# A change to a kernel

A Trainium2 kernel in Tile. Each change is traced through the code before it is run; then its result is given, and at the end why.

## The inputs

From the reference program:

~~~python
D_MODEL = 1024
BATCH = 1
SEQ = 512
DEPTH = 2
GRID_W = 64
CTX_LEN = 256
N_MIXERS = 2
N_DN_LAYERS = (DEPTH + N_MIXERS - 1) // N_MIXERS
N_DA_LAYERS = DEPTH // N_MIXERS
DN_HEADS = 8
DN_DK = 128
DN_DV = 128
DN_CONV = 5
DN_CHUNK = 64
DA_HEADS = 8
DA_DIM = 64
DA_QBLOCK = 128
ROPE_BASE = 10000.0
FFN_HIDDEN = -(-(8 * D_MODEL) // (3 * 256)) * 256
DEEPNORM_ALPHA = (2.0 * DEPTH) ** 0.25
DEEPNORM_BETA = (8.0 * DEPTH) ** -0.25
LN_EPS = 1e-5
RMS_EPS = 1e-6
N_MEM = 256
HEAD_DIM = 64
SWA_HEADS = 8
SWA_KV_HEADS = 2
SWA_GROUP = SWA_HEADS // SWA_KV_HEADS
WINDOW = 128
SB_HEADS = 8
SB_BLOCK = 128
HGRN_HEAD_DIM = 128
HGRN_HEADS = D_MODEL // HGRN_HEAD_DIM
HGRN_CHUNK = 32
XA_HEADS = 4
XA_HEAD_DIM = D_MODEL // XA_HEADS
D_FF = 128 * ((8 * D_MODEL // 3 + 127) // 128)
CONV_WIDTH = 3
ROPE_THETA = 10000.0
EPS = 1e-6
N_EVEN = (DEPTH + 1) // 2
N_ODD = DEPTH // 2
SWA_Q_W = SWA_HEADS * HEAD_DIM
SWA_KV_W = SWA_KV_HEADS * HEAD_DIM
SB_W = SB_HEADS * HEAD_DIM
def setup_inputs(seed=0):
    out = dict(first_inputs(seed))
    for name, value in second_inputs(seed + 1).items():
        if name != "x":
            out[name + "_2"] = value
    return out
def setup_inputs(seed=0):
    import zlib
    import numpy as np
    out = dict(_drawn_inputs(seed))
    spreads = {}
    factors = {'ada_b': 3.438,
     'dn_norm_g': 8.0,
     'da_lambda': 8.0,
     'da_subln_g': 8.0,
     'norm_cross_2': 8.0,
     'norm_mem_2': 8.0,
     'swa_q_norm_2': 8.0,
     'swa_k_norm_2': 8.0,
     'swa_sinks_2': 31.64,
     'hgrn_o_norm_2': 6.224,
     'xa_q_norm_2': 8.0,
     'xa_k_norm_2': 8.0,
     'norm_ffn_2': 3.683,
     'ffn_conv_b_2': 3.87}
    for name, (base, spread) in spreads.items():
        noise = np.random.default_rng([zlib.crc32(name.encode()), seed]).standard_normal(out[name].shape)
        drawn = base * np.exp(spread * noise) if base else spread * noise
        out[name] = jnp.asarray(drawn.astype(out[name].dtype))
    for name, factor in factors.items():
        out[name] = (out[name] * factor).astype(out[name].dtype)
    return out
~~~

## The kernel

This version passes the check below. Parts that the changes do not touch are left out, as marked.

~~~python
import itertools
import math
import contextlib
from contextlib import ExitStack
import numpy as np
import concourse.bass as bass
import concourse.tile as tile
from concourse import mybir
from concourse.masks import make_identity
from concourse._compat import with_exitstack
F32 = mybir.dt.float32
F32R = mybir.dt.float32r
# ... lines 13 to 18 left out
P = 128
D = 1024
NK = D // P
SEQ = 512
CTX = 256
TOK = SEQ + CTX
NT = SEQ // P
NTA = TOK // P
# ... lines 27 to 33 left out
MUL, ADD, SUB, MAX = ALU.mult, ALU.add, ALU.subtract, ALU.max
class Kernel:
# ... lines 36 to 58 left out
    def pool(self, name, bufs=1, space=None, side=None):
# ... lines 60 to 112 left out
    def open_w(self, raw, hi, unit, side):
        return unit, self.pool("wraw", raw, side=side), self.pool("whi", hi, side=side), self.pool("wlo", hi, side=side)
    def use_w(self, w):
        self.unit, self.wr, self.wh, self.wl = w
# ... lines 117 to 132 left out
    def mm(self, out, lhsT, rhs, start=True, stop=True):
        self.nc.tensor.matmul(out, lhsT=lhsT, rhs=rhs, start=start, stop=stop)
# ... lines 135 to 154 left out
    def split(self, hi, lo, src, hi_eng):
        hi_eng.copy(hi, src) if hi_eng is self.nc.scalar else hi_eng.tensor_copy(hi, src)
        self.nc.vector.tensor_tensor(out=lo, in0=src, in1=hi.bitcast(F32), op=SUB)
    def weights(self, src, a, mul=None):
        nc = self.nc
        raw = self.t(self.wr, [P, self.unit], "wr")
        hi = self.t(self.wh, [P, self.unit], "wh", F32R)
        lo = self.t(self.wl, [P, self.unit], "wl", F32R)
        nc.sync.dma_start(out=raw.rearrange("p (a b) -> p a b", a=a), in_=src)
        if mul is not None:
            nc.vector.tensor_tensor(out=raw, in0=raw, in1=mul, op=MUL)
        nc.scalar.copy(hi, raw)
        nc.vector.tensor_tensor(out=lo, in0=raw, in1=hi.bitcast(F32), op=SUB)
# ... lines 168 to 182 left out
    def ws_tile(self, ps, wk, j, segs, kts=range(NK)):
        for kt in kts:
            h, l = (a[:, j * P:(j + 1) * P] for a in wk(kt))
            for q, (w_, x_) in enumerate(((h, 0), (h, 1), (l, 0))):
                for p, seg in zip(ps, segs):
                    self.mm(p, w_, seg[x_](kt), start=(kt == 0 and q == 0), stop=(kt == NK - 1 and q == 2))
# ... lines 189 to 211 left out
    def ts_pair_steps(self, wk, hh, hl, t, out):
        ps = self.bank("g").rearrange("p (t n) -> p t n", t=2)
        out.append(ps)
        for a in range(2):
            if a:
                yield
            ts = slice((t + a) * P, (t + a + 1) * P)
            self.ts_tile(ps[:, a, :], wk, range(NK), lambda k: hh[k][:, ts], lambda k: hl[k][:, ts], n=256)
    def ts_tile(self, ps, wk, kts, xh, xl, c0=0, n=512):
        kts = list(kts)
        for kt in kts:
            hi, lo = wk(kt)
            for q, (x_, w_) in enumerate(((xh, hi), (xl, hi), (xh, lo))):
                self.mm(ps[:, 0:n], x_(kt), w_[:, c0:c0 + n],
# ... lines 226 to 236 left out
        ps = self.bank()
# ... lines 238 to 250 left out
    def raw_weights(self, src, a):
        if self.ada_own:
            raw = self.t(self.aw, [P, self.unit], "araw", bufs=self.ada_own)
        else:
            raw = self.t(self.stage, [P, self.unit], "araw", bufs=16)
        raw = raw.rearrange("p (a b) -> p a b", a=a)
        self.nc.sync.dma_start(out=raw, in_=src)
        return raw
    def ada_block(self, l, n, row):
        nc = self.nc
        w = self.i["ada_w"][l]
        ps = self.bank("a" if self.ada_own else "g")
        per = self.unit // 512
        for u in range(NK // per):
            r0 = u * per * P
            raw = self.raw_weights(w[r0:r0 + per * P, n * 512:(n + 1) * 512].rearrange("(a p) m -> p a m", p=P), per)
            for a in range(per):
                kt = per * u + a
                r = slice(32 * (kt % 4), 32 * (kt % 4) + 32)
                self.mm(ps[r, :], self.s4[:, kt, :], raw[:, a, :], start=(kt < 4), stop=(kt >= 4))
        nc.scalar.copy(row, ps)
    def ada_cols(self, l, sec):
        nc = self.nc
        dst = self.t(self.ap, [P, NK, 2], f"ada{sec}", bufs=2)
        for hf in range(2):
# ... lines 276 to 278 left out
            for q in range(4):
                self.mm(ps[:, 2 * q:2 * q + 2], row[:, q * P:(q + 1) * P], self.sel[:, 2:4])
# ... lines 281 to 284 left out
    def ada_bc_store(self, l, sec, dst):
        nc = self.nc
        for hf in range(2):
# ... lines 288 to 291 left out
            self.mm(ps[0:2, :], self.sel[:, 0:2], row)
# ... lines 293 to 323 left out
    def deltanet(self, xp, xT, scratch, zs, gts, later):
# ... lines 325 to 338 left out
        def modulated(sh, sc, ks):
            scs = sc[:, ks[0]:ks[0] + 4, :]
            nc.vector.tensor_scalar(out=scs, in0=scs, scalar1=1.0, scalar2=None, op0=ADD)
            for k in ks:
                for v, c in enumerate((slice(0, SEQ), slice(SEQ, TOK))):
# ... lines 344 to 347 left out
                    eng.tensor_tensor(out=lo, in0=x, in1=hi.bitcast(F32), op=SUB)
# ... lines 349 to 363 left out
        one = lambda shape, tag, bufs=1, dt=F32: self.t(hp, shape, tag, dt, bufs)
# ... lines 365 to 396 left out
        ps = self.bank()
        for b, m in enumerate((self.le, self.ge, self.ones, self.ones, self.gt, self.lt)):
            h = 8 * (b % 2)
            self.mm(ps[:, b * 48:(b + 1) * 48], m, g[:, :, h:h + 8])
# ... lines 401 to 426 left out
        ps = {0: proj(0, first=first)}
        inv = self.dn_prepare(ps[0], one, g)
        ps[1] = proj(1, lambda n: fill(0, n))
# ... lines 430 to 455 left out
    def take(self, steps, n=None):
        for _ in itertools.islice(steps, n):
# ... lines 458 to 460 left out
    def dn_gate(self, half, w, hh, hl, onep, zs):
        nc = self.nc
        wk = self.ts_weights(w, 0, NK, 3072 + 256 * half, ncol=256)
        for t in range(0, NTA, 2):
# ... lines 465 to 467 left out
            for a in range(2):
                ts = slice((t + a) * P, (t + a + 1) * P)
                nc.sync.dma_start(out=zs[2 * half:2 * half + 2, :, ts].rearrange("h p d -> p h d"),
                                  in_=th[:, a, :].rearrange("p (h d) -> p h d", h=2))
    def dn_project(self, grp, w, segs, one, onep, conv_silu2, beta, eg, fill, first):
# ... lines 473 to 479 left out
        def sums(src, tag):
# ... lines 481 to 483 left out
            for a in range(3):
                o = self.dn_col(2 * a)
                self.mm(ps[32 * a:32 * a + 32, 0:256], self.ones[:, 0:32], sq[:, o:o + 256])
# ... lines 487 to 550 left out
    def dn_prepare(self, p, one, g):
# ... lines 552 to 555 left out
        for j, h in enumerate(heads):
# ... lines 557 to 563 left out
            for c0, c1 in ((0, NT), (NT, NTA)):
                n = (c1 - c0) * P
                ps = self.bank("i")
                for d in range(2):
                    self.mm(ps[:, 0:n], (self.gt, self.lt)[d], rE[d][:, c0:c1, :], start=(d == 0), stop=(d == 1))
                nc.scalar.activation(gam[:, c0:c1, :], ps[:, 0:n].rearrange("p (c f) -> p c f", f=P), AF.Exp)
            for c in range(0, NTA, 2):
                ps = self.bank("i").rearrange("p (c s f) -> p c s f", c=2, s=2)
                for cc in range(2):
                    o = self.dn_col(c + cc)
                    self.mm(ps[:, cc], qk[j][:, 0, o:o + P], qk[j][:, :, o:o + P])
                for d in range(2):
                    u = d * 12 + j * 6 + c
                    for cc in range(2):
                        nc.vector.scalar_tensor_tensor(out=Wt[:, u + cc, :], in0=ps[:, cc, 0, :],
                                                       scalar=sv[j][:, c + cc, d:d + 1], in1=gam[:, c + cc, :],
# ... lines 580 to 589 left out
    def dn_invert(self, Wt, one):
# ... lines 591 to 593 left out
        for b in range(4):
            r = slice(32 * b, 32 * b + 32)
# ... lines 596 to 603 left out
        for j in range(31):
# ... lines 605 to 609 left out
            nc.vector.tensor_tensor(out=T[:, j + 1:32, 0:k], in0=T[:, j + 1:32, 0:k], in1=tv, op=SUB)
# ... lines 611 to 616 left out
        for b in range(4):
            r = slice(32 * b, 32 * b + 32)
# ... lines 619 to 621 left out
        S = lambda b: slice(32 * b, 32 * b + 32)
        def rc(d, q):
            return (2 * q, 2 * q + 1) if d == 0 else (2 * q + 1, 2 * q)
        ps = self.bank("i")[:, 0:384].rearrange("p (u f) -> p u f", f=32)
        for u in range(12):
            for d in range(2):
                for q in range(2):
                    a, b = rc(d, q)
                    self.mm(ps[S(b), u, :], Wd_[d][S(a), u, S(b)], blkT[d][S(a), u, :])
        R = one([P, 12, 32], "invR")
        nc.scalar.activation(R, ps, AF.Copy, scale=-1.0)
        ps = self.bank("i")[:, 0:384].rearrange("p (u f) -> p u f", f=32)
        ps2 = self.bank("i")[:, 0:384].rearrange("p (u f) -> p u f", f=32)
        for u in range(12):
            for d in range(2):
                for q in range(2):
                    a, b = rc(d, q)
                    self.mm(ps[S(a), u, :], R[S(b), u, :], blk[d][S(b), u, :])
                    if q == d:
                        self.mm(ps2[S(b), u, :], blk[d][S(b), u, :], R[S(b), u, :])
# ... lines 642 to 653 left out
        H = (slice(0, 64), slice(64, 128))
        for j in range(2):
            ps = self.bank("i")[:, 0:384].rearrange("p (u f) -> p u f", f=64)
            for u in range(6):
                for d in range(2):
                    self.mm(ps[H[1 - d], u, :], Wd_[d][H[d], 6 * j + u, H[1 - d]], U64[H[d], 6 * j + u, :])
# ... lines 660 to 662 left out
            for u in range(6):
                for d in range(2):
                    self.mm(ps[H[d], u, :], R[H[1 - d], u, :], Wd_[d][H[1 - d], 6 * j + u, H[1 - d]])
            for d in range(2):
                nc.vector.tensor_copy(Wd_[d][H[d], 6 * j:6 * j + 6, H[1 - d]], ps[H[d]])
    def dn_scan(self, p, inv, eg, neg, one):
# ... lines 669 to 680 left out
        for st in range(NTA):
# ... lines 682 to 685 left out
            B = lambda n: slice(n * P, (n + 1) * P)
# ... lines 687 to 693 left out
            if st:
                pk, pq = self.bank(), self.bank()
                for n, j, d, c, u, e, o in info:
                    self.mm(pk[:, B(n)], qk[j][:, 0, o:o + P], state[n])
# ... lines 698 to 702 left out
                for n, j, d, c, u, e, o in info:
                    self.mm(pq[:, B(n)], qk[j][:, 1, o:o + P], state[n])
# ... lines 705 to 707 left out
            for n, j, d, c, u, e, o in info:
                self.mm(pv[:, B(n)], Wt[:, u, :], r[n])
# ... lines 710 to 716 left out
            if st < NTA - 1:
                pa = self.bank()
                for n, j, d, c, u, e, o in info:
                    self.mm(pa[:, B(n)], ktok[j][:, c, :], vd[n])
# ... lines 721 to 737 left out
            for n, j, d, c, u, e, o in info:
                self.mm(po[:, B(n)], qm[d][:, j, :], vs[n])
# ... lines 740 to 774 left out
        on = self.t(yp, [P, TOK], "on", bufs=2)
# ... lines 776 to 787 left out
    def scaled_split(self, hi, lo, ps, scale):
        nc = self.nc
        nc.scalar.activation(hi, ps, AF.Copy, scale=scale)
        nc.vector.scalar_tensor_tensor(out=lo, in0=ps, scalar=scale, in1=hi.bitcast(F32), op0=MUL, op1=SUB)
# ... lines 792 to 821 left out
    def proj_steps(self, w, xh, xl, k0, k1, tiles, evac, ncol=512):
        for c0 in range(0, D, ncol):
            wk = self.ts_weights(w, k0, k1 - k0, c0, ncol=ncol)
            for t in tiles:
                ts = slice(t * P, (t + 1) * P)
# ... lines 827 to 830 left out
    def proj_residual(self, w, xh, xl, k0, k1, tiles, evac, ncol=512):
# ... lines 832 to 849 left out
    def layernorm_affine(self, x, g, b, pool):
        nc = self.nc
        rs, mean = self.ln_stats(x, pool)
        nc.vector.scalar_tensor_tensor(out=x, in0=x, scalar=mean, in1=g, op0=SUB, op1=MUL)
# ... lines 854 to 858 left out
    def transpose_split(self, xt, hh, hl, t0, t1, sc, sh, pool, tag="s"):
        nc = self.nc
        n = (t1 - t0) * P
        for k in range(NK):
# ... lines 863 to 868 left out
            else:
# ... lines 870 to 876 left out
                nc.vector.tensor_tensor(out=lo, in0=tmp[:, 0:n], in1=hi.bitcast(F32), op=SUB)
    def fold_cols(self, tag, g, b, sc, sh):
        nc = self.nc
        s = self.t(self.ap, [P, NK, 2], tag + "s")
        t = self.t(self.ap, [P, NK, 2], tag + "t")
        gt, go = self.cols[g]
        bt, bo = self.cols[b]
        bc = lambda a, o: a[:, o:o + NK].unsqueeze(2).to_broadcast([P, NK, 2])
        nc.vector.tensor_scalar(out=sc, in0=sc, scalar1=1.0, scalar2=None, op0=ADD)
        nc.vector.tensor_tensor(out=s, in0=sc, in1=bc(gt, go), op=MUL)
        nc.vector.tensor_tensor(out=t, in0=sc, in1=bc(bt, bo), op=MUL)
        nc.vector.tensor_tensor(out=t, in0=t, in1=sh, op=ADD)
        return (lambda v: (lambda k: s[:, k, v:v + 1])), (lambda v: (lambda k: t[:, k, v:v + 1]))
    def new_h(self, name, n, side, nk=NK):
        p = self.pool(name, side=side)
        hh = [self.t(p, [P, n], f"{name}h{k}", F32R) for k in range(nk)]
        hl = [self.t(p, [P, n], f"{name}l{k}", F32R) for k in range(nk)]
        return p, hh, hl
    def ffn(self, ntok, emit_hidden, w_down, acc, sb, nring, sizes, add=False, before=None, final=None, mul=None,
            order=None):
        nc = self.nc
        tiles = range(ntok // P)
        def add_to(t, c0, ps, first):
            a = acc[t][:, c0:c0 + 512]
            if first:
                nc.scalar.copy(a, ps)
            else:
                nc.vector.tensor_tensor(out=a, in0=ps, in1=a, op=ADD)
        def down(kt, n, hi, lo, out):
            wk = self.ts_weights(w_down, kt, n, 0, ncol=1024, mul=mul)
            for t in (tiles if out is None or order is None else order):
                ts = slice(t * P, (t + 1) * P)
                for c0 in (0, 512):
                    ps = self.bank("g")
                    self.ts_tile(ps, wk, range(kt, kt + n), lambda k: hi[k - kt][:, ts], lambda k: lo[k - kt][:, ts], c0=c0)
                    if out is None:
                        add_to(t, c0, ps, kt == 0 and not add)
                    else:
                        out(t, c0, ps)
                yield t
        sizes = list(sizes)
        kt, late = 0, None
        hi, lo = [], []
        for k in range(0, NFF, 2):
            a = [self.t(sb, [P, ntok], "fh", F32R, nring) for _ in range(2)]
            b = [self.t(sb, [P, ntok], "fl", F32R, nring) for _ in range(2)]
            emit_hidden(k // 2, a, b)
            hi, lo = hi + a, lo + b
            if late is not None:
                for t in down(*late, None):
                    pass
                late = None
                if len(sizes) == 1 and before is not None:
                    before()
                    before = None
            n = sizes[0]
            if len(hi) >= n:
                late = (kt, n, hi[:n], lo[:n])
                kt, hi, lo = kt + n, hi[n:], lo[n:]
                sizes.pop(0)
        yield from down(*late, final)
    def diff_attention(self, hh, hl, yh, yl, sb, spare, later, after):
        nc, i = self.nc, self.i
        w = i["da_w_in"][0]
        li = 0.8 - 0.6 * math.exp(-0.3)
        one = lambda shape, tag, bufs=1, dt=F32: self.t(sb, shape, tag, dt, bufs)
        cos, sin = spare[0][:, 0:SEQ], spare[0][:, SEQ:2 * SEQ]
        kraw = spare[1][:, 0:TOK]
        nc.sync.dma_start(out=cos, in_=i["rope_cos"])
        nc.sync.dma_start(out=sin, in_=i["rope_sin"])
        lam = one([P, TOK], "p", 3)[:, 0:256].rearrange("p (a b) -> p a b", a=4)
        nc.sync.dma_start(out=lam, in_=i["da_lambda"].rearrange("o a b -> o (a b)").broadcast_to([P, 256])
                          .rearrange("p (a b) -> p a b", a=4))
        lp = one([P, TOK], "p", 3)[:, 0:128].rearrange("p (a b) -> p a b", a=2)
        nc.vector.tensor_tensor(out=lp, in0=lam[:, 0::2, :], in1=lam[:, 1::2, :], op=MUL)
        ls = one([P, 2], "ls")
        nc.vector.tensor_reduce(out=ls, in_=lp, axis=AX.X, op=ADD)
        nc.scalar.activation(ls, ls, AF.Exp)
        nlam = one([P, 1], "nlam")
        nc.vector.tensor_tensor(out=nlam, in0=ls[:, 1:2], in1=ls[:, 0:1], op=SUB)
        nc.vector.tensor_scalar(out=nlam, in0=nlam, scalar1=-li, scalar2=None, op0=ADD)
        gcol = one([P, 1], "gcol")
        nc.vector.tensor_scalar(out=gcol, in0=self.col("da_subln_g0"), scalar1=1.0 - li, scalar2=None, op0=MUL)
        swap = [(p + 16) % 32 for p in range(32)]
# ... lines 961 to 967 stand in the diff
            nc.vector.tensor_tensor(out=dst, in0=dst, in1=rot, op=ADD)
        def project(pr, out):
            q, kx, v = {}, {}, one([P, NTA, 256], "v", 2)
# ... lines 971 to 984 stand in the diff
                kx[j] = one([P, 2, TOK], "k", 3, F32R)
                for cc in range(2):
                    own, other = halves[cc], halves[1 - cc]
                    nc.scalar.copy(kx[j][own, cc, :], kraw[own])
                    nc.vector.tensor_tensor(out=kx[j][other, cc, :], in0=kraw[own], in1=kx[j][own, cc, :].bitcast(F32),
                                            op=SUB)
            keys = self.gemm_steps(w, D + 256 * pr, [[lat], [cx]], ev_k)
            queries = self.gemm_steps(w, 256 * pr, [[lat]], ev_q)
            def values(tiles):
                for t in tiles:
                    ps = []
                    yield from self.ts_pair_steps(wk, hh, hl, t, ps)
                    nc.scalar.copy(v[:, t:t + 2, :], ps[0])
                    yield
            if pr:
                yield next(keys)
                yield next(keys)
            with self.hp(100 if pr == 0 else 0):
                wk = self.ts_weights(w, 0, NK, 2 * D + 256 * pr, ncol=256)
                if pr == 0:
                    self.take(values((4,)))
            if pr:
                yield from values((0, 2, 4))
            yield from keys
            yield from queries
            if pr == 0:
                yield from values((0, 2))
        def attend(h, q, kx, v, work, steps):
            po = self.bank("o")
            r0 = one([P, NT], "r0", 2)
# ... lines 1015 to 1025 stand in the diff
                    nm = one([P, 1], "nm", 4)
                    nc.vector.tensor_reduce(out=nm, in_=s[cc][:, :, 0:384], axis=AX.XY, op=MAX, negate=True)
                    nc.vector.tensor_scalar(out=nm, in0=nm, scalar1=0.125, scalar2=None, op0=MUL)
                    p.append(one([P, TOK], "p", 3))
                    nc.scalar.activation(p[cc].rearrange("p (f k) -> p f k", f=2), s[cc][:, :, 0:384], AF.Exp,
                                         scale=0.125, bias=nm, accum_out=sm[:, cc:cc + 1])
                rt = one([P, 1], "rt", 3)
                nc.vector.reciprocal(rt, sm[:, 1:2])
                nc.vector.scalar_tensor_tensor(out=rt, in0=rt, scalar=sm[:, 0:1], in1=nlam, op0=MUL, op1=MUL)
                nc.vector.reciprocal(r0[:, t:t + 1], sm[:, 0:1])
                nc.vector.scalar_tensor_tensor(out=p[0], in0=p[1], scalar=rt, in1=p[0], op0=MUL, op1=ADD)
                aT = one([P, NTA, P], "aT", 2)
                for c0, c1 in ((0, 4), (4, 6)):
                    ps = self.bank("a")
                    for c in range(c0, c1):
                        self.tr(ps[:, (c - c0) * P:(c - c0 + 1) * P], p[0][:, c * P:(c + 1) * P])
                    pv = ps.rearrange("p (c q) -> p c q", q=P)[:, 0:c1 - c0, :]
                    nc.scalar.copy(aT[:, c0:c1, :], pv)
                for c in range(NTA):
                    self.mm(po[:, t * P:(t + 1) * P], aT[:, c, :], v[:, c, :], start=(c == 0), stop=(c == NTA - 1))
            self.take(work, next(steps, 0))
            if h == len(yh):
                y = one([P, 2, TOK], "k", 3, F32R)
                yh.append(y[:, 0, 0:SEQ])
                yl.append(y[:, 1, 0:SEQ])
            self.head_norm_out(po, NT, yh[h], yl[h], gcol, one, scale=r0, tag="a")
        out = []
        self.take(project(0, out))
        self.banks()
        for pr in range(4):
            q, kx, v = out[pr]
            work = project(pr + 1, out) if pr < 3 else after(spare[1], lambda: one([P, TOK], "p", 3)[:, 0:SEQ])
            for j in range(2):
                attend(2 * pr + j, q[j], kx[j], v[:, :, j * P:(j + 1) * P], work,
                       iter((self.da_fill if pr < 3 else self.da_last)[j]))
            self.take(work)
            if pr == 0:
                later()
        self.banks(g="gago", s="2")
    def head_norm_out(self, po, n, yh, yl, gcol, one, gate=None, scale=None, tag="g"):
        nc = self.nc
        o = one([P, n, P], "ho", 1)
        pv = po[:, 0:n * P].rearrange("p (t d) -> p t d", d=P)
        nc.vector.tensor_tensor(out=o, in0=pv, in1=gate if scale is None else scale.unsqueeze(2).to_broadcast([P, n, P]),
                                op=MUL)
        ms = one([P, n], "hms", 2)
        for t in range(n):
            sq = one([P, P], "hsq", 1)
            nc.scalar.activation(sq, pv[:, t, :], AF.Square, scale=1.0 if scale is None else scale[:, t:t + 1],
                                 accum_out=ms[:, t:t + 1])
        self.rsqrt(ms, ms, 1.0 / P, RMS_EPS)
        nc.vector.tensor_tensor(out=o, in0=o, in1=ms.unsqueeze(2).to_broadcast([P, n, P]), op=MUL)
        ps = self.bank(tag)
        for t in range(n):
            self.tr(ps[:, t * P:(t + 1) * P], o[:, t, :])
        self.scaled_split(yh, yl, ps[:, 0:n * P], gcol)
    def residual_ln(self, x, t, c0, n, src, gt, tmp, alpha=ALPHA):
        nc = self.nc
        nc.vector.tensor_tensor(out=tmp[:, 0:n], in0=src, in1=gt[:, c0:c0 + n], op=MUL)
        xs = x[t][:, c0:c0 + n]
        nc.vector.scalar_tensor_tensor(out=xs, in0=xs, scalar=alpha, in1=tmp[:, 0:n], op0=MUL, op1=ADD)
    def residual_ends(self, x, acc, gt, pool):
        nc = self.nc
        def before():
            for t in range(len(acc)):
                for c0 in (0, 512):
                    self.residual_ln(x, t, c0, 512, acc[t][:, c0:c0 + 512], gt(t), self.t(pool, [P, 512], "rtmp", bufs=1))
        def final(t, c0, ps):
            tmp = self.t(pool, [P, 512], "rtmp2", bufs=2)
            nc.vector.tensor_tensor(out=tmp, in0=ps, in1=gt(t)[:, c0:c0 + 512], op=MUL)
            xs = x[t][:, c0:c0 + 512]
            nc.vector.tensor_tensor(out=xs, in0=xs, in1=tmp, op=ADD)
        return before, final
    def swiglu_hidden(self, l, segs, sb, ntok, halves=None):
        nc, i = self.nc, self.i
        wg, wu = i["ffn_w_gate"][l], i["ffn_w_up"][l]
        offs, o = [], 0
        for s in segs:
            offs.append((o, s[2]))
            o += s[2]
        groups = [[s] for s in segs]
        def emit(pair, hi, lo):
            sg = {}
            def ev_g(j, ps):
                sg[j] = self.t(sb, [P, ntok], "sg", bufs=2)
                for (o, n), p in zip(offs, ps):
                    nc.scalar.activation(sg[j][:, o:o + n], p[:, 0:n], AF.Silu)
            def ev_u(j, ps):
                for (o, n), p in zip(offs, ps):
                    s = sg[j][:, o:o + n]
                    nc.vector.tensor_tensor(out=s, in0=p[:, 0:n], in1=s, op=MUL)
                nc.scalar.copy(hi[j], sg[j])
                nc.vector.tensor_tensor(out=lo[j], in0=sg[j], in1=hi[j].bitcast(F32), op=SUB)
            if pair == 0 and halves:
                self.gemm_halves(((wg, 0, ev_g), (wu, 0, ev_u)), halves)
                return
            self.gemm_ws(wg, 256 * pair, groups, ev_g)
            self.gemm_ws(wu, 256 * pair, groups, ev_u)
        return emit
    def first_block(self):
        nc, i = self.nc, self.i
        self.ap = self.pool("ada", side="right")
        self.aw = self.pool("adaw", side="right")
        xp = self.pool("dn_x", side="right")
        self.stage = self.pool("stage", 2, side="right")
        self.ada_setup()
        self.load_cols()
        xT = self.load_transposed(i["x"][0], i["ctx"][0], xp)
        gts = self.t(self.dr, [4, 2, D], "gts")
        osc = self.t(self.dr, [8, P, TOK], "osc")
        zs = self.t(self.dr, [8, P, TOK], "zs")
        mod = {}
        def fold(name, l, s0, g, b):
            mod[name] = self.fold_cols(name, g, b, mod[l, s0 + 1], mod[l, s0])
        def cols(l, s, f=None):
            for n, mod[l, s] in enumerate(self.ada_cols(l, s)):
                if f and n:
# ... lines 1143 to 1146 left out
        steps = itertools.chain.from_iterable((
# ... lines 1148 to 1151 left out
        def prep(n=1):
            for _ in itertools.islice(steps, n):
# ... lines 1154 to 1190 left out
        before, final = self.residual_ends(x, acc, lambda t: gt1[t >= NT], gp)
# ... lines 1192 to 1220 left out
        def affine():
            for n, op, k in (("ln2_g", MUL, 3), ("ln2_b", ADD, 4)):
                for hf, (y, q) in enumerate(((yh, "h"), (yl, "l"))):
                    c = slice(hf * 512, (hf + 1) * 512)
# ... lines 1225 to 1304 left out
        one = lambda shape, tag, dt=F32: self.t(pool, shape, tag, dt)
# ... lines 1306 to 1338 left out
    def ab_mixer(self, hh, hl, yh, yl, sb, done_h, fill):
        nc, i = self.nc, self.i
        w = i["ab_w_in_2"][0]
        one = lambda shape, tag, bufs=1, dt=F32: self.t(sb, shape, tag, dt, bufs)
# ... lines 1343 to 1345 left out
        at = self.pool("swa", side="right")
        on = lambda shape, tag, bufs=1, dt=F32: self.t(at, shape, tag, dt, bufs)
# ... lines 1348 to 1355 left out
        pr = lambda shape, tag, bufs=1, dt=F32: self.t(prep, shape, tag, dt, bufs)
        raw = [pr([P, 12, 64], "raw", NT) for _ in range(NT)]
        wk = {}
        for c, t in ((0, 0), (0, 1), (1, 0), (1, 1), (0, 2), (0, 3), (1, 2), (1, 3), (2, 0), (2, 1), (2, 2), (2, 3)):
            if c not in wk:
                wk[c] = self.ts_weights(w, 0, NK, 256 * c, ncol=256)
            ts = slice(t * P, (t + 1) * P)
            ps = self.bank("g")
            self.ts_tile(ps, wk[c], range(NK), lambda k: hh[k][:, ts], lambda k: hl[k][:, ts], n=256)
            nc.scalar.copy(raw[t][:, 4 * c:4 * c + 4, :], ps[:, 0:256].rearrange("p (h d) -> p h d", d=64))
# ... lines 1366 to 1374 left out
        rot = [pr([P, 12, 64], "rot2", NT) for _ in range(NT)]
        for t in range(NT):
            x = raw[t][:, 0:10, :]
            nc.scalar.copy(va[:, t, :], raw[t][:, 10:12, :].rearrange("p h d -> p (h d)"))
            sq = pr([P, 10, 64], "sq2", 1)
            nc.scalar.activation(sq, x, AF.Square)
            ms = pr([P, 10], "ms2", 2)
# ... lines 1382 to 1386 left out
            xv = raw[t][:, 0:10, :].rearrange("p h (s d) -> p (h s) d", s=2)
            t1 = pr([P, 20, 32], "t1", 2)
# ... lines 1389 to 1391 left out
            s4 = raw[t][:, 0:10, :].rearrange("p h (s d) -> p h s d", s=2)
            r4 = rot[t].rearrange("p h (s d) -> p h s d", s=2)
            for h0, h1, dst in ((0, 8, r4[:, 0:8]), (8, 10, r4[:, 8:12:2])):
                nc.vector.tensor_tensor(out=dst[:, :, 0, :], in0=c4[:, h0:h1, 0, :], in1=s4[:, h0:h1, 1, :], op=SUB)
                nc.vector.tensor_tensor(out=dst[:, :, 1, :], in0=c4[:, h0:h1, 1, :], in1=s4[:, h0:h1, 0, :], op=ADD)
            nc.scalar.copy(rot[t][:, 9:12:2, :], rot[t][:, 8:12:2, :])
        for b in range(6):
            ps = self.bank()
            for t in range(NT):
                self.tr(ps[:, t * P:(t + 1) * P], rot[t].rearrange("p h d -> p (h d)")[:, b * P:(b + 1) * P])
# ... lines 1402 to 1406 left out
        on = lambda shape, tag, bufs=1, dt=F32: self.t(swp, shape, tag, dt, bufs)
# ... lines 1408 to 1414 left out
        for n in range(NT):
# ... lines 1416 to 1420 left out
            for g4 in range(2):
                s2 = self.bank2()
                sv = s2[:, :, 0:2 * nk].rearrange("p r (e k) -> p r e k", e=2)
                for e in range(2):
                    for par in range(2):
                        r = slice(64 * par, 64 * par + 64)
                        self.mm(sv[:, par, e, :], qaT[r, 2 * g4 + e, n * P:(n + 1) * P],
# ... lines 1428 to 1437 left out
                nc.vector.tensor_tensor(out=es, in0=sk, in1=m, op=SUB)
# ... lines 1439 to 1448 left out
                for par in range(2):
# ... lines 1450 to 1455 left out
                    for e in range(2):
                        h = 4 * g4 + 2 * e + par
                        for kk in range(nb):
                            o = e * nk + kk * P
                            self.mm(po[:, 64 * h:64 * h + 64], pT[:, par, o:o + P],
# ... lines 1461 to 1467 left out
        for b in range(4):
# ... lines 1469 to 1472 left out
            nc.vector.tensor_tensor(out=yl[b], in0=ps, in1=yh[b].bitcast(F32), op=SUB)
# ... lines 1474 to 1481 left out
        at = self.pool("stick", side="right")
        on = lambda shape, tag, bufs=1, dt=F32: self.t(at, shape, tag, dt, bufs)
# ... lines 1484 to 1486 left out
        for b in range(4):
            po = self.bank("o")
            for n in range(NT):
                nk = (n + 1) * P
                s2 = self.bank2()[:, :, 0:nk]
                for par in range(2):
                    r = slice(64 * par, 64 * par + 64)
                    self.mm(s2[:, par, :], qbT[r, b, n * P:(n + 1) * P], kbT[r, b, 0:nk])
# ... lines 1495 to 1510 left out
                nc.vector.tensor_tensor(out=c, in0=s2, in1=c, op=SUB)
# ... lines 1512 to 1520 left out
                for m in range(n + 1):
                    for par in range(2):
                        h = 2 * b + par
                        self.mm(po[64 * par:64 * par + 64, n * P:(n + 1) * P], vb[:, m, 64 * h:64 * h + 64],
                                aT[:, par, m * P:(m + 1) * P], start=(m == 0), stop=(m == n))
            nc.scalar.copy(yh[4 + b], po)
            nc.vector.tensor_tensor(out=yl[4 + b], in0=po, in1=yh[4 + b].bitcast(F32), op=SUB)
# ... lines 1528 to 1566 left out
    def unit_rows(self, ps, pool, bufs=4):
# ... lines 1568 to 1570 left out
        nc.scalar.activation(kn, ps, AF.Square, accum_out=ss)
# ... lines 1572 to 1575 left out
    def cross_attention(self, l, hh, hl, kT, v_, yh, yl, sb, fill):
        nc = self.nc
        w = self.i["xa_w_q_2"][l]
        one = lambda shape, tag, bufs=1, dt=F32: self.t(sb, shape, tag, dt, bufs)
        def project(h):
            wk = self.ts_weights(w, 0, NK, 256 * h, ncol=256)
            qn[h] = []
            for t in range(NT):
                ts = slice(t * P, (t + 1) * P)
# ... lines 1585 to 1588 left out
        def attend(h, qn):
# ... lines 1590 to 1604 left out
            for t2 in range(2):
                ps = self.bank("s").rearrange("p (t m) -> p t m", t=2)
                for t in range(2):
                    o = (2 * t2 + t) * P
                    for f in range(2):
                        for n, (a, b) in enumerate(passes):
                            self.mm(ps[:, t, :], q[a][:, f, o:o + P], k[b][:, f, :], start=(f == n == 0), stop=(f == 1 and n == 2))
# ... lines 1612 to 1624 left out
                ts = slice(256 * t2, 256 * t2 + 256)
                self.split(pT[0][:, :, ts], pT[1][:, :, ts], pt.rearrange("p (m q) -> p m q", m=2), nc.scalar)
            more()
            for f in range(2):
                po = self.bank("s")
                for mm_ in range(2):
                    for n, (a, b) in enumerate(passes):
                        self.mm(po, v[a][:, mm_, f * P:f * P + P], pT[b][:, mm_, :], start=(mm_ == n == 0),
                                stop=(mm_ == 1 and n == 2))
                nc.scalar.copy(yh[2 * h + f], po)
                nc.vector.tensor_tensor(out=yl[2 * h + f], in0=po, in1=yh[2 * h + f].bitcast(F32), op=SUB)
        qn = {}
        first, second = project(0), project(1)
        for steps in (first, second, first, second):
            self.take(steps, 2)
        for h in range(4):
            if 0 < h < 3:
                self.take(project(h + 1))
            attend(h, qn[h])
    def hgrn_mixer(self, hh, hl, yh, yl, sb, done_h, fill):
        nc, i = self.nc, self.i
        w = i["hgrn_w_in_2"][0]
        one = lambda shape, tag, bufs=1, dt=F32: self.t(sb, shape, tag, dt, bufs)
# ... lines 1648 to 1652 left out
        nc.vector.tensor_tensor(out=le, in0=lr, in1=mx.unsqueeze(1).to_broadcast([P, 2, NK]), op=SUB)
# ... lines 1654 to 1692 left out
        def project(pr):
# ... lines 1694 to 1697 left out
            def ev_f(j, ps):
                k = 2 * pr + j
# ... lines 1700 to 1704 left out
                kx = one([P, SEQ], "kx", self.hg_bufs[1])
                nc.vector.scalar_tensor_tensor(out=b, in0=ps[0], scalar=0.0, in1=a, op0=ALU.min, op1=SUB)
                nc.vector.scalar_tensor_tensor(out=kx, in0=ps[0], scalar=-1.0, in1=b, op0=MUL, op1=ADD)
# ... lines 1708 to 1713 left out
                nc.vector.scalar_tensor_tensor(out=bk, in0=kx, scalar=lno[:, k:k + 1], in1=c, op0=ADD, op1=SUB)
                nc.scalar.activation(kx, kx, AF.Exp, bias=lno[:, k:k + 1])
                fT[j] = (c, kx, bk)
            self.gemm_ws(w, D + 256 * pr, [[seg]], ev_f)
            sg = one([P, NT, 256], "sg", 2)
            wk = self.ts_weights(w, 0, NK, 3 * D + 256 * pr, ncol=256)
# ... lines 1720 to 1726 left out
            self.gemm_ws(w, 256 * pr, [[seg]], ev_q)
            v = one([P, NT, 256], "v", 2)
            wk = self.ts_weights(w, 0, NK, 2 * D + 256 * pr, ncol=256)
# ... lines 1730 to 1733 left out
        for pr in range(4):
            qT, fT, v, sg = nxt
            for j in range(2):
                cs = slice(j * P, (j + 1) * P)
                last = iter(self.hgrn_fill[j] if pr == 3 else ())
                self.hgrn_head(2 * pr + j, qT[j], *fT[j], v[:, :, cs], sg[:, :, cs], masks, scT[j], yh, yl, one,
                               lambda: fill(next(last, 0)))
            if pr < 3:
                nxt = project(pr + 1)
            if pr == 2:
                done_h()
        self.banks(g="gago", s="2")
    def hgrn_head(self, h, q, b, k, bk, v, sg, masks, sc, yh, yl, one, more):
# ... lines 1747 to 1758 left out
        for lv in (0, 1, 2, 4, 8, 16, 32, 64):
            if lv:
# ... lines 1761 to 1766 left out
                (nc.gpsimd if lv in self.hg_pool else nc.vector).tensor_tensor(
                    out=xv[:, :, 1, :], in0=bv[:, :, 1, :], in1=piv, op=SUB)
# ... lines 1769 to 1773 left out
            if lv <= 16:
                ps = self.bank()[:, 0:P].rearrange("p (c f) -> p c f", f=32)
                for c in range(NT):
                    for blk in range(4):
                        o = c * P + 32 * blk
                        self.mm(ps[32 * blk:32 * blk + 32, c, :], ls[:, o:o + 32], rs[:, o:o + 32])
# ... lines 1780 to 1783 left out
            elif lv == 32:
                ps = self.bank()[:, 0:P].rearrange("p (c f) -> p c f", f=32)
                for c in range(NT):
                    for hf in range(2):
                        o = c * P + 64 * hf
                        self.mm(ps[64 * hf:64 * hf + 32, c, :], x[:, o:o + 32], x[:, o + 32:o + 64])
                for hf in range(2):
                    nc.scalar.copy(sc[64 * hf:64 * hf + 32, :, 64 * hf + 32:64 * hf + 64], ps[64 * hf:64 * hf + 32])
            else:
                ps = self.bank()[:, 0:256].rearrange("p (c f) -> p c f", f=64)
                for c in range(NT):
                    self.mm(ps[0:64, c, :], x[:, c * P:c * P + 64], x[:, c * P + 64:c * P + P])
                nc.scalar.copy(sc[0:64, :, 64:P], ps[0:64])
            more()
        for blk in range(4):
            r = slice(32 * blk, 32 * blk + 32)
# ... lines 1800 to 1808 left out
        for c in range(NT):
            o = po[:, c * P:(c + 1) * P]
            self.mm(o, sc[:, c, :], v[:, c, :], start=True, stop=(c == 0))
            if c:
                self.mm(o, e[:, c * P:(c + 1) * P], st, start=False, stop=True)
            if c < NT - 1:
                pa = self.bank()
                self.mm(pa[:, 0:P], kt[:, c, :], v[:, c, :])
# ... lines 1817 to 1824 left out
    def conv_hidden(self, l, seg, halves, sb):
# ... lines 1826 to 1844 left out
        def emit(pair, hi, lo):
# ... lines 1846 to 1849 left out
            def ev_u(j, ps):
# ... lines 1851 to 1853 left out
                nc.vector.tensor_tensor(out=lo[j], in0=u, in1=hi[j].bitcast(F32), op=SUB)
# ... lines 1855 to 1860 left out
    def second_block(self, X, x):
# ... lines 1862 to 1868 left out
        for l in range(DEPTH):
# ... lines 1870 to 1877 left out
            def done_h():
# ... lines 1879 to 1883 left out
                steps = self.mem_kv(l, kvp, mp, kT, v, sb)
                steps = itertools.chain(steps, self.proj_steps(w_out, yh, yl, 0, mix_part, range(NT), add))
                self.take(steps, 1)
                kv.extend((kvp, mp, kT, v, steps))
# ... lines 1888 to 1892 left out
            kvp, mp, kT, v, steps = kv
            sb.release()
            self.take(steps)
            mp.release()
            self.banks(g="gago", s="2")
            qp, qh, ql = self.new_h(f"q{l}", SEQ, "left")
            ln = self.pool("ln", side="right")
            xr = {}
            def ev(t, c0, ps):
                add(t, c0, ps)
                if c0:
                    self.normed_tile(x, t, xr, qh, ql, f"norm_cross{l}", ln)
# ... lines 1905 to 1910 left out
            steps = self.proj_steps(w_o, yh, yl, 0, part, range(NT), add)
            self.cross_attention(l, qh, ql, kT, v, yh, yl, sb, lambda n: self.take(steps, n))
            self.take(steps)
# ... lines 1914 to 2003 left out
~~~

## The check

Each version is built for the chip and then run in the instruction-level simulator with its race detector on. The run must end, and the outputs must be finite and agree with the reference within bounds. A version can fail by a data race, a semaphore race, a deadlock, NaN or inf, wrong values, a read of memory that it has not written, or a refusal by the build. The simulator fills memory that was never written with NaN and refuses most reads of bytes that still belong to an earlier tile. Tile gives a tile its slot at its first write; tiles of one tag take their slots in the order in which the code first writes them, while other ready work may be reordered; a deadlock over slots is found when the kernel is built.

## Change 1, to the kernel above

~~~diff
--- before.py
+++ after.py
@@ -961,7 +961,7 @@
         seg = lambda a, b: (lambda k: hh[k][:, a:b], lambda k: hl[k][:, a:b], b - a)
         lat, cx = seg(0, SEQ), seg(SEQ, TOK)
         def rope(dst, ps):
-            rot = one([P, SEQ], "rot", 1)
+            rot = one([P, NT, P], "ho", 1).rearrange("p t d -> p (t d)")
             nc.vector.stream_shuffle(rot, ps, swap)
             nc.vector.tensor_tensor(out=dst, in0=ps, in1=cos, op=MUL)
             nc.vector.tensor_tensor(out=rot, in0=rot, in1=sin, op=MUL)
@@ -971,14 +971,15 @@
             out.append((q, kx, v))
             halves = (slice(0, 64), slice(64, 128))
             def ev_q(j, ps):
-                raw = one([P, SEQ], "qraw")
+                raw = kraw[:, 0:SEQ]
                 rope(raw, ps[0])
-                q[j] = one([P, 3, SEQ], "q", 2, F32R)
+                q[j] = one([P, 4, SEQ], "q", 2, F32R)
                 for cc in range(2):
                     own, other = halves[cc], halves[1 - cc]
                     nc.scalar.copy(q[j][own, cc, :], raw[own])
                     (nc.vector, nc.gpsimd)[cc].tensor_copy(q[j][other, cc, :], raw[own])
-                    nc.vector.tensor_tensor(out=q[j][own, 2, :], in0=raw[own], in1=q[j][own, cc, :].bitcast(F32), op=SUB)
+                    nc.gpsimd.memset(q[j][other, 2 + cc, :].bitcast(F32), 0.0)
+                    nc.vector.tensor_tensor(out=q[j][own, 2 + cc, :], in0=raw[own], in1=q[j][own, cc, :].bitcast(F32), op=SUB)
             def ev_k(j, ps):
                 rope(kraw[:, 0:SEQ], ps[0])
                 nc.scalar.copy(kraw[:, SEQ:TOK], ps[1][:, 0:CTX])
@@ -1015,11 +1016,10 @@
             for t in range(NT):
                 s = [self.bank2() for _ in range(2)]
                 for cc in range(2):
-                    cp = slice(64 * cc, 64 * cc + 64)
                     for f in range(2):
                         fs = slice(f * 384, (f + 1) * 384)
                         self.mm(s[cc][:, f, 0:384], q[:, cc, t * P:(t + 1) * P], kx[:, cc, fs], stop=False)
-                        self.mm(s[cc][:, f, 0:384], q[cp, 2, t * P:(t + 1) * P], kx[cp, cc, fs], start=False)
+                        self.mm(s[cc][:, f, 0:384], q[:, 2 + cc, t * P:(t + 1) * P], kx[:, cc, fs], start=False)
                 self.take(work, next(steps, 0))
                 p, sm = [], one([P, 2], "sm", 3)
                 for cc in range(2):
~~~

### Trace

1. Hunks in order.
 - `rope`: the `rot` scratch moves from tag "rot" to tag "ho", one slot, [P, 4, 128] viewed as [P, 512].
 - `ev_q`: `raw` moves from tag "qraw" to `kraw[:, 0:SEQ]`, a part of `spare[1]`. The q tile grows from 3 to 4 planes. A GpSimd memset fills `[other, 2 + cc]`, and the residual goes to `[own, 2 + cc]` instead of plane 2.
 - `attend`: `cp` goes. The second matmul reads all 128 partitions of q plane 2+cc and of `kx[:, cc, fs]`.

2. Coverage of q. For cc=0, own is 0:64 and other is 64:128. Plane 0 gets 0:64 from the scalar copy and 64:128 from the vector copy. Plane 2 gets 64:128 from the memset and 0:64 from SUB. For cc=1, own is 64:128. Plane 1 is written by scalar on 64:128 and GpSimd on 0:64; plane 3 by memset on 0:64 and SUB on 64:128. Are all bytes read by `q[:, 2 + cc, ...]` written? Columns 0:512 of all four planes are complete before t=0 reads 0:128 and t=3 reads 384:512. No NaN can enter there.

3. Arithmetic. `kx[own, cc]` holds the high part of k and `kx[other, cc]` the residual. Matmul one gives qhi·khi + qhi·klo. The old second matmul gave qlo·khi with K=64. The new one gives qlo·khi + 0·klo, with klo finite and written over 0:768 by ev_k. The sum is the same. The operands have 128 partitions on both sides and 384 columns, 1536 bytes, within one 2 KiB bank. The first has start true and stop false, the second start false and stop true, over the same output, so the written bits serve as before. MATMULs complete in program order.

4. Is the memset legal? GpSimd writes SBUF, start partition 64 or 0, 64 partitions, fp32, no PSUM. The target is an F32R tile viewed as F32, and 0.0 is identical in a rounded format, so values are safe. Whether the builder demands an F32R-typed producer for a matmul operand is not printed, and the Trainium skill does not say. This stays a residual risk. The copies around it touch other partitions or another plane, so no GpSimd instruction reads another core's fresh output through the memset.

5. Shape and lifetime of `rot`. "ho" in `head_norm_out` is `one([P, n, P], "ho", 1)` with n=NT=4: 2048 bytes per partition, the same pool through `one`. The view `p (t d)` has 512 contiguous columns, matching `ps`, `cos` and `sin`. `rot` is fully written by `stream_shuffle` before its first read and dies at the final ADD. No yield stands inside `rope` or `head_norm_out`, so the two uses never interleave in the code.

6. Space. q: two slots grow by 2048 bytes each, +4096. Removed: "rot" 2048 and "qraw" 2048 (bufs default 1), -4096. "ho" is unchanged. Net 0 bytes.

7. Does `kraw` still hold k data when `ev_q` overwrites it? `yield from keys` ends before `yield from queries` in every branch, so both ev_k calls are issued before ev_q(0). Their copies and SUBs read `kraw`; Tile orders the new write after those reads. ev_q(1) likewise follows the reads of ev_q(0), and the next pair's ev_k follows ev_q(1). For pr=3, `after(spare[1], ...)` is created after `self.take(work)` has drained project(3). `cos` and `sin` lie in `spare[0]`, untouched.

8. Can these new waits close a cycle? Tag "k" has 3 slots: ev_k(0) of the next pair takes the third, ev_k(1) waits for head 0's last score matmuls. Its reads of `kraw` then delay the rope of ev_q(0), which may hold "ho" and its PSUM input. Head 0's `head_norm_out` comes later in the code than the rope of ev_k(0) and waits for that rope. The rope of ev_q(0) needs score matmuls of head 0 and, through "ho", `head_norm_out` of head 0, which does not need the rope of ev_q(0).

9. Same question for q's 2 slots. ev_q(0) copies wait for head 0's scores; ev_q(1)'s rope waits for those copies through `kraw`, as it formerly waited through "qraw". ev_q(1)'s own copies wait for head 1's scores, but its rope has already freed "ho". Scores use `bank2`, the transposes `bank("a")`, and the output `bank("o")`. The tag of the projection banks is left out in `gemm_steps`; the printed lines show no score depending on a blocked rope.

10. In `rope`, could `dst` and `rot` alias? They are `kraw` and a "ho" slot, distinct pools. The VectorE inputs at 0:128 start in quadrant 0. In SUB, `raw[own]` and `q[own]` start in the same quadrant. No hang pattern arises.

11. The forecast is a pass. The riskiest new access is the full-partition read of q plane 2+cc, closed by the memset of `[other, 2 + cc]` beside the SUB of `[own, 2 + cc]`. The remaining doubts are the F32-typed memset into an F32R operand at build, and, less, the coupling through "ho" and `kraw`.

Verdict before the run: it passes the check (chance of passing: 82 in 100).

### Result

The version passed the check. It also gave the right result on a Trainium2 chip.

## Why change 1 passed

A near version deadlocked:

~~~text
DeadlockException: Deadlock detected!
Tile q_2579_13785 (needed by I-13790, InstTensorCopy from kernel.py::984) is waiting for a slot of tag 'q' of pool 'da' (bufs=1); all of that tag's slots are held by q_2476_13089.
Tile s2_2603_13905 (needed by I-13907, InstMatmult from kernel.py::134) is waiting for a slot of tag 's2' of pool 'ps' (bufs=2); all of that tag's slots are held by s2_2592_13862, s2_2593_13863.
Tile wh_2722_14545 (needed by I-14548, InstTensorCopy from kernel.py::166) is waiting for a slot of tag 'wh' of pool 'whi' (bufs=4); all of that tag's slots are held by wh_2635_14011, wh_2638_14017, wh_2656_14127, wh_2659_14133.
[cut]
~~~

From that version to this one (the hunks that bear on the fault; 4 others are left out):

~~~diff
--- before.py
+++ after.py
@@ -978,10 +974,11 @@
                 raw = kraw[:, 0:SEQ]
                 rope(raw, ps[0])
-                q[j] = one([P, 2, SEQ], "q", 1, F32R)
+                q[j] = one([P, 4, SEQ], "q", 2, F32R)
                 for cc in range(2):
                     own, other = halves[cc], halves[1 - cc]
                     nc.scalar.copy(q[j][own, cc, :], raw[own])
                     (nc.vector, nc.gpsimd)[cc].tensor_copy(q[j][other, cc, :], raw[own])
-                    nc.vector.tensor_tensor(out=qlow[j][own, cc, :], in0=raw[own], in1=q[j][own, cc, :].bitcast(F32), op=SUB)
+                    nc.gpsimd.memset(q[j][other, 2 + cc, :].bitcast(F32), 0.0)
+                    nc.vector.tensor_tensor(out=q[j][own, 2 + cc, :], in0=raw[own], in1=q[j][own, cc, :].bitcast(F32), op=SUB)
             def ev_k(j, ps):
                 rope(kraw[:, 0:SEQ], ps[0])
~~~

The easiest place to break was the lifetime of the query tiles. `project` makes `q[0]` and `q[1]` before the pair's two `attend` calls read them. The line `q[j] = one([P, 4, SEQ], "q", 2, F32R)` gives two slots. The next pair's first tile can then take over once head 0's scores are done, and its second once head 1's are.

The near version wrote `one([P, 2, SEQ], "q", 1, F32R)`. Its message says so: `q_2579_13785` waits at an InstTensorCopy for tag 'q' with bufs=1, held by `q_2476_13089`. The waits for 's2' and 'wh' likely belong to the same jam. The message is cut, so the whole cycle, and which pair's tiles these are, is not shown. The rule comes from the message and the check: a slot is given at first write, and a cycle over slots is found at build. That version gives no program, so nothing reached a chip.

Values hold because `q[j][other, 2 + cc, :]` is zeroed and `q[j][own, 2 + cc, :]` holds the residual. The 128-row product is thus qlo·khi plus 0·klo. The "ho" scratch has the same 2048 bytes per partition as the old "rot". The pool's net growth is 0: q adds 2 × 2048, and "rot" and "qraw" give back 2 × 2048.

The trace in hindsight. The forecast was right. Step 9 decided it: it follows the two q slots to head 0's and head 1's scores. Steps 2 and 3 decided the values. Step 8's "comes later in the code" rests on `da_fill` and `gemm_steps`, which are left out, and step 9 says openly that the projection bank tag is unseen. Step 10's "distinct pools" also rests on an unprinted origin of `spare[1]`. The result settles for this version the doubt about the F32 memset into an F32R tile at build, and the coupling through "ho" and `kraw`: it built, passed the simulator and was right on the chip.

To carry over. When per-head tiles are widened or merged to save space, follow the readers that each tile of one tag still has, and check that none of them waits for a write that itself needs the slot this tile holds.
